# A change to a kernel

A Trainium2 kernel in raw Bass for eight cores. Each change is traced through the code before it is run; then its result is given, and at the end why.

## The inputs

From the reference program:

~~~python
D_MODEL = 1024
BATCH = 8
SEQ = 4096
DEPTH = 1
CONV_CH = 1024
CONV_WIDTH = 31
ATTN_GROUPS = ((128, 1), (512, 4), (2048, 16))
HEADS_PER_GROUP = 8
HEAD_DIM = 64
N_ATTN_HEADS = HEADS_PER_GROUP * len(ATTN_GROUPS)
ATTN_WIDTH = N_ATTN_HEADS * HEAD_DIM
SLOT_WIDTH = HEADS_PER_GROUP * HEAD_DIM
N_BRANCH = 2
D_FF = 2816
FFN_CONV_WIDTH = 3
RMS_EPS = 1e-6
LN_EPS = 1e-5
MASK_VALUE = -1e30
SPLIT_SIZES = (CONV_CH, CONV_CH, ATTN_WIDTH, ATTN_WIDTH, ATTN_WIDTH)
IN_WIDTH = sum(SPLIT_SIZES) + N_BRANCH * D_MODEL
def setup_inputs(seed: int = 0) -> dict:
    key = jax.random.key(seed)
    ks = jax.random.split(key, 17)
    f32 = jnp.float32
    def nrm(k, shape, scale):
        return jax.random.normal(k, shape, f32) * scale
    return {
        "x": jax.random.normal(ks[0], (BATCH, SEQ, D_MODEL), f32),
        "norm_mix_g": 1.0 + nrm(ks[1], (DEPTH, D_MODEL), 0.05),
        "w_in": nrm(ks[2], (DEPTH, D_MODEL, IN_WIDTH), D_MODEL ** -0.5),
        "b_gate": nrm(ks[3], (DEPTH, N_BRANCH * D_MODEL), 0.01),
        "conv_dw_w": nrm(ks[4], (DEPTH, CONV_WIDTH, CONV_CH), CONV_WIDTH ** -0.5),
        "conv_dw_b": nrm(ks[5], (DEPTH, CONV_CH), 0.01),
        "conv_ln_g": 1.0 + nrm(ks[6], (DEPTH, CONV_CH), 0.05),
        "conv_ln_b": nrm(ks[7], (DEPTH, CONV_CH), 0.01),
        "w_conv_out": nrm(ks[8], (DEPTH, CONV_CH, D_MODEL), CONV_CH ** -0.5),
        "w_attn_out": nrm(ks[9], (DEPTH, SLOT_WIDTH, D_MODEL), SLOT_WIDTH ** -0.5),
        "w_out": nrm(ks[10], (DEPTH, D_MODEL, D_MODEL), D_MODEL ** -0.5),
        "norm_ffn_g": 1.0 + nrm(ks[11], (DEPTH, D_MODEL), 0.05),
        "w_up": nrm(ks[12], (DEPTH, D_MODEL, 2 * D_FF), D_MODEL ** -0.5),
        "ffn_dw_w": nrm(ks[13], (DEPTH, FFN_CONV_WIDTH, 2 * D_FF), FFN_CONV_WIDTH ** -0.5),
        "ffn_dw_b": nrm(ks[14], (DEPTH, 2 * D_FF), 0.01),
        "w_down": nrm(ks[15], (DEPTH, D_FF, D_MODEL), D_FF ** -0.5),
        "norm_final_g": 1.0 + nrm(ks[16], (D_MODEL,), 0.05),
    }
~~~

## The kernel

This version passes the check below. Parts that the changes do not touch are left out, as marked.

~~~python
from contextlib import ExitStack
import numpy as np
import concourse.bass as bass
import concourse.mybir as mybir
from concourse.bass_utils import run_bass_kernel_spmd
F32 = mybir.dt.float32
BF16 = mybir.dt.bfloat16
I32 = mybir.dt.int32
AF = mybir.ActivationFunctionType
ALU = mybir.AluOpType
S_LEN = 4096
D = 1024
NCORES = 8
GROUPS = ((1, 4096), (4, 1024), (16, 256))
VROW = 24 * 65
V_G1, V_BGA, V_BGB, V_LNG, V_LNB, V_G2, V_FB, V_FW, V_N = 0, 8, 16, 24, 32, 40, 48, 92, 224
def cap(base, dims):
    return bass.AP(tensor=base.tensor, offset=base.offset, ap=[list(base.ap[0])] + [list(d) for d in dims])
def dap(t, offset, dims):
    return bass.AP(tensor=t, offset=offset, ap=[list(d) for d in dims])
def mm_group(e, out, pairs):
    n = len(pairs)
    ins = None
    for i, (lhsT, rhs) in enumerate(pairs):
        ins = e.matmul(out, lhsT=lhsT, rhs=rhs, start=(i == 0), stop=(i == n - 1))
    return ins
def build():
    nc = bass.Bass("TRN2", target_bir_lowering=False)
    def din(name, shape):
        return nc.dram_tensor(name, list(shape), F32, kind="ExternalInput")
# ... lines 31 to 47 left out
    out_d = nc.dram_tensor("out", [S_LEN, D], F32, kind="ExternalOutput").ap()
    y_scr = nc.dram_tensor("y_scr", [S_LEN, 1024], BF16, kind="Internal")
    wp_scr = nc.dram_tensor("wp_scr", [1024, 64], BF16, kind="Internal")
    mA_scr = nc.dram_tensor("mA_scr", [1024, S_LEN], BF16, kind="Internal")
    v_scr = nc.dram_tensor("v_scr", [S_LEN, VROW], BF16, kind="Internal")
    attn_scr = nc.dram_tensor("attn_scr", [512, S_LEN], BF16, kind="Internal")
    h_scr = nc.dram_tensor("h_scr", [S_LEN, D], F32, kind="Internal")
    act_scr = nc.dram_tensor("act_scr", [2816, S_LEN], BF16, kind="Internal")
    top = ExitStack()
    with top:
        cnt = [0]
        def sb(st, name, shape, dt):
            cnt[0] += 1
            return st.enter_context(nc.sbuf_tensor("t%d_%s" % (cnt[0], name), list(shape), dt))
        def sem(name):
            return top.enter_context(nc.semaphore(name))
        def sem_list(name, n):
            return [sem("%s%d" % (name, i)) for i in range(n)]
        ps = top.enter_context(nc.psum_tensor("ps", [128, 4096], F32))
        psb = ps.bitcast(BF16)
        def bank(k):
            return ps[:, k * 512:(k + 1) * 512]
# ... lines 70 to 76 left out
        DW = sb(top, "DW", [128, 448], F32)
        VW = sb(top, "VW", [128, 448], F32)
        def vcol(c, n=1):
            return vecs[:, c:c + n]
        def tr8(e, src, tb):
            ins = None
            for kc in range(8):
                ins = e.transpose(psb[:, tb * 1024 + kc * 128: tb * 1024 + (kc + 1) * 128],
                                  src[:, kc * 128:(kc + 1) * 128], ident[:])
            return ins
        def norm_to_uT(e, i, tb, gcol):
            return e.tensor_tensor(out=uT[:, :, i * 128:(i + 1) * 128],
                                   in0=cap(psb[:, tb * 1024: tb * 1024 + 1], [[128, 8], [1, 128]]),
                                   in1=cap(vcol(gcol), [[1, 8], [0, 128]]), op=ALU.mult)
        stW1 = ExitStack()
        wco = sb(stW1, "wco", [128, 8, 1024], BF16)
        wgA = sb(stW1, "wgA", [128, 8, 1024], BF16)
        wco_in, wgA_in = sem("wco_in"), sem("wgA_in")
        v_out = sem_list("v_out", 2)
        with ExitStack() as st:
            z = [sb(st, "z%d" % i, [128, 32, 512], BF16) for i in range(2)]
            w01 = [wgA, wco]
            with ExitStack() as st1:
                iot = sb(st1, "iot", [128, 448], I32)
                xt = [sb(st1, "xt%d" % i, [128, D], F32) for i in range(4)]
                junk = sb(st1, "junk", [128, D], BF16)
                xs = [sb(st1, "xs%d" % i, [128, D], BF16) for i in range(2)]
            zT = [sb(st, "zT%d" % i, [128, 8, 130], BF16) for i in range(2)]
            Wb = [sb(st, "Wb%d" % i, [128, 8, 4, 64], BF16) for i in range(2)]
            ys = [sb(st, "ys%d" % i, [128, 32, 128], BF16) for i in range(2)]
            wv2 = sb(st, "wv2", [128, 8, 512], BF16)
# ... lines 108 to 111 left out
            rstd = [sb(st, "rstd%d" % i, [128, 1], F32) for i in range(2)]
            A_, G_, TR_, T1_, Y_, VB_ = (0, 1), (2, 3), (4, 5), (4, 5), (6, 7), (0, 1, 2, 3)
            vecs_in, consts, iota_p, ident_v = sem("vecs_in"), sem("consts"), sem("iota_p"), sem("ident_v")
            x_in = sem_list("x_in", 4)
            sq_a, std_p, rstd_p, xs_p, tr_t, uT_v = (sem("r0_sq_a"), sem("r0_std_p"), sem("r0_rstd_p"),
                                                     sem("r0_xs_p"), sem("r0_tr_t"), sem("r0_uT_v"))
            w0_in, w1_in, wv01_in, wv2_in, wp_in = sem("w0_in"), sem("w1_in"), sem_list("wv01_in", 4), sem("wv2_in"), sem("wp_in")
            cb_in, wb_in, y_out = sem_list("cb_in", 2), sem_list("wb_in", 2), sem_list("y_out", 2)
            a_t, g_t, t1_t, y_t, v_t = sem("a_t"), sem("g_t"), sem("t1_t"), sem("y_t"), sem("v_t")
            sg_a, zT_a, v1_a, v2_a = sem("sg_a"), sem("zT_a"), sem("v1_a"), sem("v2_a")
            z_v, y_v, v0_v = sem("z_v"), sem("y_v"), sem("v0_v")
            zero_p, vset_p, vset2_p = sem("zero_p"), sem("vset_p"), sem("vset2_p")
            v2_out = sem_list("v2_out", 2)
            wv01 = z[1][:, 0:16, :]
            vt01 = [cap(z[1][:, 16 + 3 * i, 0:1], [[65, 16], [1, 65]]) for i in range(2)]
            vt2 = [cap(z[0][:, 2 * i, 0:1], [[65, 8], [1, 65]]) for i in range(2)]
            def w_ap(hf, kc, is_g):
                return w01[hf][:, kc, is_g * 512:(is_g + 1) * 512]
            def wv_ap(kc, n):
                return wv2[:, kc, :] if n == 2 else wv01[:, 2 * kc + n, :]
            def u_tile(kc, r):
                return cap(uT[:, kc, r:r + 1], [[32, 128]])
            def v_psum(u):
                bk = VB_[u % 4]
                return cap(ps[:, bk * 512: bk * 512 + 1], [[64, 8], [1, 64]])
            with nc.Block() as blk:
                @blk.sync
                def _(e):
                    def v01_store(i):
                        e.wait_ge(v0_v, i + 1)
                        e.wait_ge(v1_a, i + 1)
                        e.dma_start(out=dap(v_scr, i * 128 * VROW, [[VROW, 128], [65, 16], [1, 65]]),
                                    in_=vt01[i % 2]).then_inc(v_out[i % 2], 16)
                    def v2_store(i):
                        e.wait_ge(v2_a, i + 1)
                        e.dma_start(out=dap(v_scr, i * 128 * VROW + 16 * 65, [[VROW, 128], [65, 8], [1, 65]]),
                                    in_=vt2[i % 2]).then_inc(v2_out[i % 2], 16)
                    e.dma_start(out=vecs[:], in_=vecs_d).then_inc(vecs_in, 16)
                    for i in range(32):
                        if i >= 4:
                            e.wait_ge(xs_p, i - 3)
                            e.wait_ge(sq_a, i - 3)
                        e.dma_start(out=xt[i % 4][:], in_=x_d[i * 128:(i + 1) * 128, :]).then_inc(x_in[i % 4], 16)
                        if i >= 4:
                            v01_store(i - 4)
                    for i in range(28, 32):
                        v01_store(i)
                    def bands(k):
                        if k >= 2:
                            e.wait_ge(y_t, 2 * (k - 1))
                        for c in range(4):
                            o = (32 * k + c) * 64
                            e.dma_start(out=Wb[k % 2][c:64:4, :, c, 0:48],
                                        in_=dap(wp_scr, o, [[1, 16], [256, 8], [1, 48]])).then_inc(wb_in[k % 2], 16)
                            e.dma_start(out=Wb[k % 2][64 + c:128:4, :, c, 0:32],
                                        in_=dap(wp_scr, o + 16, [[1, 16], [256, 8], [1, 32]])).then_inc(wb_in[k % 2], 16)
                            e.dma_start(out=Wb[k % 2][64 + c:128:4, :, c, 48:64],
                                        in_=dap(wp_scr, o, [[1, 16], [256, 8], [1, 16]])).then_inc(wb_in[k % 2], 16)
                    def y_store(ck):
                        e.wait_ge(y_v, 8 * (ck + 1))
                        e.dma_start(out=dap(y_scr, ck * 128, [[32 * D, 128], [D, 32], [1, 128]]),
                                    in_=ys[ck % 2][:]).then_inc(y_out[ck % 2], 16)
# ... lines 174 to 177 left out
                        if k >= 17:
                            v2_store(2 * (k - 17))
                            v2_store(2 * (k - 17) + 1)
                        if k + 1 < 32:
                            bands(k + 1)
                        if k >= 5 and k % 4 == 1:
                            y_store(k // 4 - 1)
                    v2_store(30)
                    v2_store(31)
                    y_store(7)
                    for b in range(2):
                        e.wait_ge(y_out[b], 64)
                        e.wait_ge(v_out[b], 256)
                        e.wait_ge(v2_out[b], 256)
                    e.wait_ge(wco_in, 32)
                    e.wait_ge(wgA_in, 32)
                @blk.gpsimd
                def _(e):
                    for q in range(4):
                        e.dma_start(out=cap(wv01[:, 4 * q:4 * q + 1, 0:1], [[1, 2048]]),
                                    in_=dap(w_v_d.tensor, 2 * q * 1536, [[8 * 1536, 128], [1536, 2], [1, 1024]])
                                    ).then_inc(wv01_in[q], 16)
                    e.memset(cap(z[1][:, 16, 0:1], [[1, 2576]]), 1.0).then_inc(vset_p, 1)
                    e.iota(iot[:, 0:128], [[-1, 128]], base=0, channel_multiplier=1).then_inc(iota_p, 1)
                    e.wait_ge(ident_v, 2)
                    e.iota(iot[:], [[-1, 448]], base=192, channel_multiplier=1).then_inc(iota_p, 1)
                    e.wait_ge(consts, 3)
                    for i in range(32):
                        j = i % 2
                        e.wait_ge(sq_a, i + 1)
                        if i >= 2:
                            e.wait_ge(rstd_p, i - 1)
                        e.tensor_scalar(out=std[j][:], in0=ssq[j][:], scalar1=1.0 / D, scalar2=1e-6, op0=ALU.mult,
                                        op1=ALU.add).then_inc(std_p, 1)
                        e.wait_ge(std_p, i + 1)
# ... lines 213 to 232 left out
                    for b in range(2):
                        e.memset(Wb[b][:], 0.0).then_inc(zero_p, 1)
                        e.memset(cap(zT[b][:, 0, 0:1], [[130, 8], [129, 2]]), 0.0).then_inc(zero_p, 1)
                    def bias(q):
                        if q >= 2:
                            e.wait_ge(y_v, 16 * (q - 1))
                        e.dma_start(out=cbias[q % 2][:], in_=dap(cb_d.tensor, q * 256, [[0, 128], [1, 256]])).then_inc(cb_in[q % 2], 16)
                    bias(0)
                    bias(1)
                    e.wait_ge(a_t, 32)
                    e.wait_ge(g_t, 32)
                    for q in range(2):
                        e.dma_start(out=wgA[:, 4 * q:4 * q + 4], in_=w_gA_d[:, 4 * q:4 * q + 4]).then_inc(wgA_in, 16)
                    e.wait_ge(t1_t, 16)
                    e.memset(cap(z[0][:, 0, 0:1], [[1, 2048]]), 1.0).then_inc(vset2_p, 1)
                    e.wait_ge(a_t, 64)
                    e.wait_ge(g_t, 64)
                    for q in range(2):
                        e.dma_start(out=wco[:, 4 * q:4 * q + 4], in_=w_co_d[:, 4 * q:4 * q + 4]).then_inc(wco_in, 16)
                    bias(2)
                    bias(3)
                @blk.tensor
                def _(e):
                    def norm_tr(i):
                        e.wait_ge(xs_p, i + 1)
                        if i >= 2:
                            e.wait_ge(uT_v, i - 1)
                        tr8(e, xs[i % 2], TR_[i % 2]).then_inc(tr_t, 1)
                    def glu(hf, r):
# ... lines 262 to 267 left out
                        else:
                            e.wait_ge(v0_v, 32)
                            e.wait_ge(v1_a, 32)
                        mm_group(e, bank(A_[n % 2]), [(u_tile(kc, r), w_ap(hf, kc, 0)) for kc in range(8)]).then_inc(a_t, 1)
                        if n >= 2:
                            e.wait_ge(sg_a, n - 1)
                        mm_group(e, bank(G_[n % 2]), [(u_tile(kc, r), w_ap(hf, kc, 1)) for kc in range(8)]).then_inc(g_t, 1)
                    def to_phase(k):
                        if k % 16 == 0:
                            e.wait_ge(z_v, 32 * (k // 16 + 1))
                        if k == 0:
                            e.wait_ge(uT_v, 32)
                        if k >= 2:
                            e.wait_ge(zT_a, k - 1)
                        for g in range(8):
                            o = 8 * (k % 16) + g
                            ins = e.transpose(psb[:, T1_[k % 2] * 1024 + g * 128: T1_[k % 2] * 1024 + (g + 1) * 128],
                                              cap(z[k // 16][:, 0, o:o + 1], [[128, 128]]), ident[:])
                        ins.then_inc(t1_t, 1)
                    def conv(k):
# ... lines 288 to 290 left out
                        for jj in range(2):
                            if k >= 1:
                                e.wait_ge(y_v, 2 * (k - 1) + jj + 1)
                            for gi in range(4):
                                g = 4 * jj + gi
                                o = Y_[jj] * 512 + gi * 128
                                e.matmul(ps[:, o:o + 128], lhsT=zT[b][:, g, 1:129], rhs=Wb[b][:, g, :, 0:32],
                                         start=True, stop=False)
                                e.matmul(cap(ps[:, o:o + 1], [[32, 4], [1, 16]]), lhsT=zT[b][:, g, 0:128],
                                         rhs=Wb[b][:, g, :, 32:48], start=False, stop=False)
                                ins = e.matmul(cap(ps[:, o + 16:o + 17], [[32, 4], [1, 16]]), lhsT=zT[b][:, g, 2:130],
                                               rhs=Wb[b][:, g, :, 48:64], start=False, stop=True)
                            ins.then_inc(y_t, 1)
                    def values01(i):
                        for n in range(2):
                            u = 2 * i + n
                            e.wait_ge(uT_v, i + 1)
                            if u >= 4:
                                e.wait_ge(v1_a if n else v0_v, i - 1)
                            for kc in range(8):
                                if u == 0 and kc % 2 == 0:
                                    e.wait_ge(wv01_in[kc // 2], 16)
                                ins = e.matmul(bank(VB_[u % 4]), lhsT=uT[:, kc, i * 128:(i + 1) * 128], rhs=wv_ap(kc, n),
                                               start=(kc == 0), stop=(kc == 7))
                            ins.then_inc(v_t, 1)
                    def values2(i):
                        if i == 0:
                            e.wait_ge(wv2_in, 16)
                        if i < 4:
                            e.wait_ge(z_v, 64)
                            e.wait_ge(sg_a, 64)
                        else:
                            e.wait_ge(v2_a, i - 3)
                        mm_group(e, bank(VB_[i % 4]), [(uT[:, kc, i * 128:(i + 1) * 128], wv_ap(kc, 2))
                                                       for kc in range(8)]).then_inc(v_t, 1)
# ... lines 326 to 346 left out
                def _(e):
                    def square(i):
                        e.wait_ge(x_in[i % 4], 16 * (i // 4 + 1))
                        if i >= 2:
                            e.wait_ge(std_p, i - 1)
                        if i >= 1:
                            e.wait_ge(sq_a, i)
                        e.activation(out=junk[:], in_=xt[i % 4][:], func=AF.Square, accum_out=ssq[i % 2][:]).then_inc(sq_a, 1)
                    def gate(n):
                        e.wait_ge(g_t, n + 1)
                        if n >= 2:
                            e.wait_ge(z_v, n - 1)
                        e.activation(out=sg[n % 2][:], in_=bank(G_[n % 2]), func=AF.Sigmoid).then_inc(sg_a, 1)
                    def phase_copy(k):
                        e.wait_ge(t1_t, k + 1)
                        if k < 2:
                            e.wait_ge(zero_p, 4)
                        else:
                            e.wait_ge(y_t, 2 * (k - 1))
                        e.activation(out=zT[k % 2][:, :, 1:129],
                                     in_=cap(psb[:, T1_[k % 2] * 1024: T1_[k % 2] * 1024 + 1], [[128, 8], [1, 128]]),
                                     func=AF.Identity).then_inc(zT_a, 1)
                    def v1_evict(i):
                        e.wait_ge(v_t, 2 * i + 2)
                        if i < 2:
                            e.wait_ge(vset_p, 1)
                        else:
                            e.wait_ge(v_out[i % 2], 16 * (i // 2))
                        e.activation(out=vt01[i % 2][:, 8:16, 0:64], in_=v_psum(2 * i + 1), func=AF.Identity).then_inc(v1_a, 1)
                    def v2_evict(i):
                        e.wait_ge(v_t, 64 + i + 1)
                        if i < 2:
                            e.wait_ge(vset2_p, 1)
                        else:
                            e.wait_ge(v2_out[i % 2], 16 * (i // 2))
                        e.activation(out=vt2[i % 2][:, :, 0:64], in_=v_psum(i), func=AF.Identity).then_inc(v2_a, 1)
                    for i in range(35):
                        if i < 32:
                            square(i)
                        if i >= 3:
                            v1_evict(i - 3)
                    for r in range(32):
                        gate(r)
                    for k in range(16):
                        gate(32 + 2 * k)
                        phase_copy(k)
                        gate(32 + 2 * k + 1)
                    for k in range(16, 32):
                        v2_evict(2 * (k - 16))
                        phase_copy(k)
                        v2_evict(2 * (k - 16) + 1)
                @blk.vector
                def _(e):
                    def norm_back(i):
                        e.wait_ge(tr_t, i + 1)
                        norm_to_uT(e, i, TR_[i % 2], V_G1).then_inc(uT_v, 1)
                    def product(hf, r):
                        n = 32 * hf + r
                        if n == 32:
                            for b in range(2):
                                e.wait_ge(v_out[b], 256)
                        e.wait_ge(a_t, n + 1)
                        e.wait_ge(sg_a, n + 1)
                        e.tensor_tensor(out=z[hf][:, 31 - r, :], in0=bank(A_[n % 2]), in1=sg[n % 2][:],
                                        op=ALU.mult).then_inc(z_v, 1)
                    def conv_out(k):
                        ck, q = k // 4, k // 8
                        if k % 8 == 0:
                            e.wait_ge(cb_in[q % 2], 16 * (q // 2 + 1))
                        if k % 4 == 0 and ck >= 2:
                            e.wait_ge(y_out[ck % 2], 16 * (ck // 2))
                        for jj in range(2):
                            c0 = (k % 4) * 32 + jj * 16
                            cq = (k % 8) * 32 + jj * 16
                            e.wait_ge(y_t, 2 * k + jj + 1)
                            e.tensor_tensor(out=ys[ck % 2][:, :, c0:c0 + 16],
                                            in0=cap(ps[:, Y_[jj] * 512: Y_[jj] * 512 + 1], [[1, 32], [32, 16]]),
                                            in1=cap(cbias[q % 2][:, cq:cq + 1], [[0, 32], [1, 16]]),
                                            op=ALU.add).then_inc(y_v, 1)
                    def v0_evict(i):
                        e.wait_ge(v_t, 2 * i + 1)
                        if i < 2:
                            e.wait_ge(vset_p, 1)
                        else:
                            e.wait_ge(v_out[i % 2], 16 * (i // 2))
                        e.tensor_copy(out=vt01[i % 2][:, 0:8, 0:64], in_=v_psum(2 * i)).then_inc(v0_v, 1)
                    e.memset(eps6[:], 1e-6).then_inc(consts, 1)
                    e.memset(eps5[:], 1e-5).then_inc(consts, 1)
                    e.memset(neghalf[:], -0.5).then_inc(consts, 1)
                    e.wait_ge(iota_p, 1)
                    e.tensor_copy(out=DW[:, 0:128], in_=iot[:, 0:128]).then_inc(ident_v, 1)
                    e.wait_ge(ident_v, 1)
                    e.tensor_scalar(out=ident[:], in0=DW[:, 0:128], scalar1=0.0, scalar2=None,
                                    op0=ALU.is_equal).then_inc(ident_v, 1)
                    e.wait_ge(iota_p, 2)
                    e.wait_ge(ident_v, 2)
                    e.tensor_copy(out=DW[:], in_=iot[:]).then_inc(ident_v, 1)
                    e.wait_ge(ident_v, 3)
# ... lines 445 to 465 left out
                    conv_out(31)
        mA_out = sem_list("mA_out", 2)
        with ExitStack() as st:
            yt = [sb(st, "yt%d" % i, [128, 4, 1024], BF16) for i in range(2)]
# ... lines 470 to 477 left out
            T2_, C_, GA_ = (0, 1), (2, 3), (4, 5)
            y_in = sem_list("y_in", 2)
            bs_v, mv_v, tn_v, mA_v = sem("bs_v"), sem("mv_v"), sem("tn_v"), sem("mA_v")
            ve_p, rs_p = sem("ve_p"), sem("rs_p")
            t2_t, c_t, ga_t = sem("t2_t"), sem("c_t"), sem("ga_t")
            silu_a, ga_a = sem("silu_a"), sem("ga_a")
            with nc.Block() as blk:
                @blk.sync
                def _(e):
                    def load(tt):
                        if tt >= 2:
                            e.wait_ge(tn_v, 4 * (tt - 1))
                        e.dma_start(out=yt[tt % 2][:], in_=dap(y_scr, tt * 512 * D, [[D, 128], [128 * D, 4], [1, D]])
                                    ).then_inc(y_in[tt % 2], 16)
# ... lines 492 to 502 left out
                def _(e):
                    for tt in range(8):
                        b = tt % 2
                        e.wait_ge(mv_v, 4 * (tt + 1))
                        if tt >= 2:
                            e.wait_ge(rs_p, tt - 1)
                        e.tensor_scalar(out=ve[b][:], in0=cap(mv[b][:, 0, 1:2], [[2, 4]]), scalar1=1.0, scalar2=1e-5,
                                        op0=ALU.mult, op1=ALU.add).then_inc(ve_p, 1)
                        e.wait_ge(ve_p, tt + 1)
                        if tt >= 2:
                            e.wait_ge(tn_v, 4 * (tt - 1))
                        e.tensor_tensor(out=rs[b][:], in0=ve[b][:], in1=cap(neghalf[:, 0:1], [[0, 4]]),
                                        op=ALU.pow).then_inc(rs_p, 1)
                @blk.tensor
                def _(e):
                    def to_channels(tt, kc):
                        u = 8 * tt + kc
                        if kc == 0:
                            e.wait_ge(tn_v, 4 * (tt + 1))
                        if u >= 2:
                            e.wait_ge(silu_a, u - 1)
                        for j in range(4):
                            o = T2_[u % 2] * 1024 + j * 128
                            ins = e.transpose(psb[:, o:o + 128], tn[tt % 2][:, j, kc * 128:(kc + 1) * 128], ident[:])
                        ins.then_inc(t2_t, 1)
# ... lines 528 to 546 left out
                def _(e):
                    def silu(tt, kc):
                        u = 8 * tt + kc
                        e.wait_ge(t2_t, u + 1)
                        if tt >= 2 and kc == 0:
                            e.wait_ge(c_t, 8 * (tt - 1))
                        e.activation(out=sT[tt % 2][:, kc, :], in_=psb[:, T2_[u % 2] * 1024: T2_[u % 2] * 1024 + 512],
                                     func=AF.Silu, bias=vcol(V_LNB + kc), scale=vcol(V_LNG + kc)).then_inc(silu_a, 1)
                    for kc in range(8):
                        silu(0, kc)
                    for tt in range(8):
                        for dc in range(8):
                            u = 8 * tt + dc
                            e.wait_ge(ga_t, u + 1)
                            if u >= 2:
                                e.wait_ge(mA_v, u - 1)
                            e.activation(out=ga[u % 2][:], in_=bank(GA_[u % 2]), func=AF.Tanh,
                                         bias=bgh[:, dc:dc + 1], scale=0.5).then_inc(ga_a, 1)
                            if tt + 1 < 8:
# ... lines 566 to 581 left out
                    def normalise(tt, j):
                        b = tt % 2
                        if j == 0:
                            e.wait_ge(rs_p, tt + 1)
                            e.wait_ge(mv_v, 4 * (tt + 1))
                            if tt >= 2:
                                e.wait_ge(t2_t, 8 * (tt - 1))
                        e.tensor_scalar(out=tn[b][:, j, :], in0=yt[b][:, j, :], scalar1=mv[b][:, j, 0:1],
                                        scalar2=rs[b][:, j:j + 1], op0=ALU.subtract, op1=ALU.mult).then_inc(tn_v, 1)
# ... lines 591 to 611 left out
        with ExitStack() as st:
# ... lines 613 to 622 left out
            NPT = 4
            NSC = 2
            LAG = 2
# ... lines 626 to 628 left out
            QK_ = (0, 1)
            SBK = ((2, 3), (4, 5))
            OB_ = (6, 7)
            seq = [(p, g) for p in range(4) for g in (2, 1, 0)]
            NSEQ = len(seq)
            def blocks_of(g):
                r, L = GROUPS[g]
                if g == 2:
                    return [(c, j) for c in range(r) for j in range(2)]
                return [(c, kb) for c in range(r) for kb in range(L // 128 + 1)]
# ... lines 639 to 641 left out
            def geom(g, c, kb):
                r, L = GROUPS[g]
                nb = L // 128
                if g == 2:
                    return 128, c * L + 128 * kb, c * L, 256
                if kb == 0:
                    return 64, c * L, c * L, 128
                if kb == nb:
                    return 64, c * L + L - 64, c * L + L - 128, 128
                return 128, c * L + 128 * kb - 64, c * L + 128 * (kb - 1), 256
            def group_end(g, c, kb):
                if g == 2:
                    return c if kb == 1 else None
                if kb >= 2 and kb % 2 == 0:
                    return c * (GROUPS[g][1] // 256) + kb // 2 - 1
                return None
            def e_view(g, j):
                if g == 2:
                    return (256, 192) if j == 0 else (256, 64)
                return (256, 128) if j == 0 else (128, 192)
            wq_in, wk_in, vb_in = sem_list("wq_in", 2), sem_list("wk_in", 2), sem_list("vb_in", 2)
            VBN = []
            vb_total = [0, 0]
# ... lines 665 to 672 left out
            def wait_group(e, ev):
                n, k = divmod(ev, 16)
                if n % 3 == 0:
                    e.wait_ge(o_a, 16 * (n // 3) + k + 1)
                else:
                    e.wait_ge(o_v, 16 * (n - n // 3 - 1) + k + 1)
            def osum_views(g, c, kb, ev):
                r = GROUPS[g][0]
                bk = OB_[ev % 2]
                if g == 2:
                    return cap(osum[0:128, 0, c:c + 1], [[S_LEN, 2], [r, 256]]), bank(bk)
                o = 256 * (kb // 2 - 1) * r + c
                return (cap(osum[0:128, 0, o:o + 1], [[S_LEN, 2], [r, 256]]),
                        cap(ps[0:128, bk * 512: bk * 512 + 1], [[256, 2], [1, 256]]))
            with nc.Block() as blk:
                @blk.gpsimd
                def _(e):
                    for n, (p, g) in enumerate(seq):
                        b = n % 2
                        if n >= 2:
                            e.wait_ge(q_t, 8 * (n - 1))
                        e.dma_start(out=wq[b][:], in_=w_q_d[4 * g + p]).then_inc(wq_in[b], 16)
                        if n >= 2:
                            e.wait_ge(k_t, 8 * (n - 1))
                        e.dma_start(out=wk[b][:], in_=w_k_d[4 * g + p]).then_inc(wk_in[b], 16)
                        if n < 2:
                            e.memset(vb[b][:], 1.0).then_inc(vone_p, 1)
# ... lines 700 to 728 left out
                    def at_store(p):
                        e.wait_ge(at_v, 16 * (p + 1))
                        e.dma_start(out=attn_scr.ap()[p * 128:(p + 1) * 128, :], in_=at[:]).then_inc(at_out, 16)
# ... lines 732 to 754 left out
                    def front(n, g, c, kb, u):
                        b = n % 2
                        KP, koff, qoff, N = geom(g, c, kb)
                        bks = SBK[u % NSC]
                        if u >= NSC:
                            e.wait_ge(p_a, u - NSC + 1)
                        for h in range(2):
                            hp = slice(64 * h, 64 * h + 64)
                            ins = e.matmul(ps[0:KP, bks[h] * 512: bks[h] * 512 + N], lhsT=kT[b][hp, koff:koff + KP],
                                           rhs=qT[b][hp, qoff:qoff + N], start=True, stop=True)
                        ins.then_inc(s_t, 1)
# ... lines 766 to 821 left out
                def _(e):
                    def norm_tile(p, tt):
                        tsl = slice(tt * 512, (tt + 1) * 512)
                        u = 8 * p + tt
                        if u >= 1:
                            e.wait_ge(rq_a, u)
                        e.activation(out=rl[64:128, :, :], in_=osum[64:128, :, tsl], func=AF.Ln).then_inc(rl_a, 1)
                        e.wait_ge(rl_a, u + 1)
                        if u >= 1:
                            e.wait_ge(at_v, 2 * u)
                        e.activation(out=rq[:], in_=rl[64:128, :, :], func=AF.Exp, scale=-1.0).then_inc(rq_a, 1)
                    def table(n, h):
                        p, g = seq[n]
                        r = GROUPS[g][0]
                        slope = 2.0 ** (-(8 * g + 2 * p + h + 1) / 3.0)
                        for j in range(2):
                            N, c0 = e_view(g, j)
                            u = 4 * n + 2 * h + j
                            if u >= 2:
                                e.wait_ge(e_v, u - 1)
                            e.activation(out=Ef[j][:, 0:N], in_=DW[:, c0:c0 + N], func=AF.Exp, scale=-slope * r).then_inc(ef_a, 1)
                    def q_evict(n, tt):
                        r, L = GROUPS[seq[n][1]]
# ... lines 845 to 848 left out
                        else:
                            qo = cap(qT[b][:, tt * ni: tt * ni + 1], [[L, r], [1, ni]])
                            qi = cap(ps[:, QK_[0] * 512: QK_[0] * 512 + 1], [[1, r], [r, ni]])
                        if n >= 2 and tt == 0:
                            e.wait_ge(s_t, B0[n - 1])
                        e.wait_ge(q_t, 8 * n + tt + 1)
                        e.activation(out=qo, in_=qi, func=AF.Identity, scale=0.125).then_inc(q_a, 1)
                    for h in range(2):
                        table(0, h)
                    for tt in range(8):
                        q_evict(0, tt)
                    for n in range(NSEQ):
                        p, g = seq[n]
                        bl = blocks_of(g)
                        for i in range(len(bl) + LAG):
                            if i < len(bl):
# ... lines 865 to 870 left out
                                e.activation(out=cap(pT[u % NPT][0:KP, 0:1], [[N, 2], [1, N]]),
                                             in_=cap(ps[0:KP, bks[0] * 512: bks[0] * 512 + 1], [[512, 2], [1, N]]),
                                             func=AF.Exp).then_inc(p_a, 1)
                            if n + 1 < NSEQ:
                                if i % 4 == 2 and i < 32:
# ... lines 876 to 883 left out
                            if i >= LAG and n % 3 == 0:
                                c, kb = bl[i - LAG]
                                ev = group_end(g, c, kb)
                                if ev is not None:
# ... lines 888 to 891 left out
                                    e.wait_ge(o_t, B0[n] + i - LAG + 1)
                                    e.activation(out=dst, in_=src, func=AF.Identity).then_inc(o_a, 1)
                @blk.vector
                def _(e):
                    def norm_tile(p, tt):
                        tsl = slice(tt * 512, (tt + 1) * 512)
                        e.wait_ge(rq_a, 8 * p + tt + 1)
                        if p >= 1 and tt == 0:
                            e.wait_ge(at_out, 16 * p)
                        for h in range(2):
                            e.tensor_tensor(out=at[64 * h:64 * h + 64, tsl], in0=osum[0:64, h, tsl], in1=rq[:, h, :],
                                            op=ALU.mult).then_inc(at_v, 1)
                    def table(n, h):
                        g = seq[n][1]
                        b = n % 2
                        for j in range(2):
                            N, c0 = e_view(g, j)
                            Et = Ea[b] if j == 0 else Eb[b]
                            e.wait_ge(ef_a, 4 * n + 2 * h + j + 1)
                            e.tensor_tensor(out=Et[:, h, 0:N], in0=Ef[j][:, 0:N], in1=VW[:, c0:c0 + N],
                                            op=ALU.mult).then_inc(e_v, 1)
# ... lines 913 to 968 left out
        with ExitStack() as st:
# ... lines 970 to 984 left out
            AO_, GB_, H_, TB_ = (0, 1), (2, 3), 4, (6, 7)
# ... lines 986 to 994 left out
                    def load_a(tt):
                        b = tt % 2
                        if tt >= 2:
                            e.wait_ge(mg_p, 8 * (tt - 1))
                        e.dma_start(out=mAt[b][:], in_=dap(mA_scr, tt * 512, [[S_LEN, 128], [128 * S_LEN, 8], [1, 512]])
                                    ).then_inc(mA_in[b], 16)
                        if tt >= 2:
                            e.wait_ge(ao_t, 8 * (tt - 1))
                        e.dma_start(out=att[b][:], in_=dap(attn_scr, tt * 512, [[S_LEN, 128], [128 * S_LEN, 4], [1, 512]])
                                    ).then_inc(at_in[b], 16)
                    def load_x(i):
                        if i < 32:
                            e.dma_start(out=xt[i % 2][:], in_=x_d[i * 128:(i + 1) * 128, :]).then_inc(x3_in[i % 2], 16)
# ... lines 1008 to 1029 left out
                    def merge(tt, dc):
                        u = tt * 8 + dc
                        b = tt % 2
                        e.wait_ge(tm_v, u + 1)
                        if dc == 0:
                            e.wait_ge(mA_in[b], 16 * (tt // 2 + 1))
                            if tt >= 2:
                                e.wait_ge(h_t, 4 * (tt - 1))
                        e.tensor_tensor(out=mg[b][:, dc, :], in0=tm[u % 2][:], in1=mAt[b][:, dc, :],
                                        op=ALU.add).then_inc(mg_p, 1)
# ... lines 1040 to 1076 left out
                    def transposes(i):
                        e.wait_ge(xs_v, i + 1)
                        if i >= 2:
                            e.wait_ge(uT_v, i - 1)
                        tr8(e, xs[i % 2], TB_[i % 2]).then_inc(tr_t, 1)
# ... lines 1082 to 1102 left out
                    def gate(u):
                        e.wait_ge(gb_t, u + 1)
                        if u >= 2:
                            e.wait_ge(tm_v, u - 1)
                        e.activation(out=gb[u % 2][:], in_=bank(GB_[u % 2]), func=AF.Tanh,
                                     bias=bgh[:, 8 + u % 8:9 + u % 8], scale=0.5).then_inc(gb_a, 1)
# ... lines 1109 to 1124 left out
                    def gated(u):
                        e.wait_ge(ao_t, u + 1)
                        e.wait_ge(gb_a, u + 1)
                        if u >= 2:
                            e.wait_ge(mg_p, u - 1)
                        e.scalar_tensor_tensor(out=tm[u % 2][:], in0=gb[u % 2][:], scalar=1.0, in1=bank(AO_[u % 2]),
                                               op0=ALU.add, op1=ALU.mult).then_inc(tm_v, 1)
                    def back(i):
                        e.wait_ge(tr_t, i + 1)
                        if i % 4 == 0:
                            e.wait_ge(gb_t, 8 * (i // 4 + 1))
                        norm_to_uT(e, i, TB_[i % 2], V_G2).then_inc(uT_v, 1)
# ... lines 1137 to 1164 left out
        NPRE = 20
        wd_in, act0_in = sem("wd_in"), sem("act0_in")
        ab_out = sem_list("ab_out", 2)
        with ExitStack() as st:
# ... lines 1169 to 1175 left out
            NT = 88
# ... lines 1177 to 1181 left out
            def banks2(b0):
                return ps[:, b0 * 512:(b0 + 2) * 512]
            def conv_cols(T):
                return (0 if T == 0 else 1024 * T - 1), (4096 if T == 3 else 1024 * T + 1023)
            with nc.Block() as blk:
                @blk.gpsimd
                def _(e):
                    for i in range(22):
                        b = i % 2
                        if i >= 2:
                            e.wait_ge(a_t, 4 * (i - 1))
                        e.dma_start(out=wua[b][:], in_=w_ua_d[i]).then_inc(wua_in[b], 16)
                        if i >= 2:
                            e.wait_ge(v_t, 4 * (i - 1))
                        e.dma_start(out=wuv[b][:], in_=w_uv_d[i]).then_inc(wuv_in[b], 16)
                        if i == 2:
                            for q in range(11):
                                e.dma_start(out=wd[:, 2 * q:2 * q + 2], in_=w_d_d[:, 2 * q:2 * q + 2]).then_inc(wd_in, 16)
# ... lines 1200 to 1222 left out
                def _(e):
                    def silu(n):
                        c0, c1 = conv_cols(n % 4)
                        e.wait_ge(ar_v, n + 1)
                        e.activation(out=ca[:, c0:c1], in_=ca[:, c0:c1], func=AF.Silu).then_inc(sa_a, 1)
                    e.wait_ge(zero_v, 2)
                    for n in range(NT):
# ... lines 1230 to 1234 left out
                        if n >= 4:
                            e.wait_ge(ar_v, n - 2)
                        e.activation(out=ua[:, usl], in_=banks2(b0), func=AF.Identity).then_inc(ua_a, 1)
                        if n >= 4:
                            e.wait_ge(ab_v, n - 2)
# ... lines 1240 to 1242 left out
                        if n >= 4:
                            e.wait_ge(vr_v, n - 2)
                        e.activation(out=uv[:, usl], in_=banks2(b0 + 2), func=AF.Identity).then_inc(uv_a, 1)
                        if n >= 4:
                            e.wait_ge(ab_v, n - 2)
# ... lines 1248 to 1254 left out
                    def tap(u, c, i, n, side, done):
                        c0, c1 = conv_cols(n % 4)
                        k = 0 if side == 0 else 2
                        e.scalar_tensor_tensor(out=c[:, c0:c1], in0=u[:, c0 + k:c1 + k], scalar=vcol(V_FW + i * 3 + k),
                                               in1=c[:, c0:c1], op0=ALU.mult, op1=ALU.add).then_inc(done, 1)
                    def product(n):
                        c0, c1 = conv_cols(n % 4)
                        i = n // 4
                        e.wait_ge(sa_a, n + 1)
                        e.wait_ge(vr_v, n + 1)
                        if i >= 1 and n % 2 == 0:
                            e.wait_ge(ab_out[n % 4 // 2], 16 * i)
                        e.tensor_tensor(out=ab[:, c0:c1], in0=ca[:, c0:c1], in1=cv[:, c0:c1],
                                        op=ALU.mult).then_inc(ab_v, 1)
# ... lines 1269 to 1302 left out
        with ExitStack() as st:
# ... lines 1304 to 1316 left out
            with nc.Block() as blk:
# ... lines 1318 to 1332 left out
                    def load_h(i):
                        if i < 32:
                            if i >= 2:
                                e.wait_ge(h2_v, i - 1)
                            e.dma_start(out=ht[i % 2][:], in_=h_scr.ap()[i * 128:(i + 1) * 128, :]).then_inc(ht_in[i % 2], 16)
# ... lines 1338 to 1386 left out
                def _(e):
                    for i in range(32):
                        k = i % 2
                        e.wait_ge(h2_v, i + 1)
                        if i >= 1:
                            e.wait_ge(std_a, i)
                        e.activation(out=junk[:], in_=h2[k][:], func=AF.Square, accum_out=ssq[k][:]).then_inc(sq_a, 1)
                        e.wait_ge(sq_a, i + 1)
                        if i >= 2:
                            e.wait_ge(rstd_v, i - 1)
                        e.activation(out=std[k][:], in_=ssq[k][:], func=AF.Sqrt, bias=eps6[:],
                                     scale=1.0 / D).then_inc(std_a, 1)
# ... lines 1399 to 1403 left out
    def chunked(w):
        n = w.shape[1] // 128
        return np.ascontiguousarray(w.reshape(8, 128, n, 128).transpose(2, 1, 0, 3))
    def rowmaj(w):
        k = w.shape[0] // 128
        return np.ascontiguousarray(w.reshape(k, 128, w.shape[1]).transpose(1, 0, 2))
    def v128(v):
        return np.ascontiguousarray(np.asarray(v, f).reshape(-1, 128).T)
# ... lines 1412 to 1447 left out
def kernel(**inputs):
    x = np.asarray(inputs["x"], np.float32)
    wts = _prep_weights(inputs)
    nc = build()
    in_maps = []
    for c in range(NCORES):
        m = dict(wts)
        m["x"] = np.ascontiguousarray(x[c])
        in_maps.append(m)
    res = run_bass_kernel_spmd(nc, in_maps, core_ids=list(range(NCORES)))
    return np.stack([np.asarray(r["out"], np.float32).reshape(S_LEN, D) for r in res.results], axis=0)
~~~

## The check

Each version is built for the chip and then run in the instruction-level simulator with its race detector on. The run must end, and the outputs must be finite and agree with the reference within bounds. A version can fail by a data race, a semaphore race, a deadlock, NaN or inf, wrong values, a read of memory that it has not written, or a refusal by the build. The simulator fills memory that was never written with NaN and refuses most reads of bytes that still belong to an earlier tile.

## Change 1, to the kernel above

~~~diff
--- before.py
+++ after.py
@@ -92,7 +92,7 @@
         wco = sb(stW1, "wco", [128, 8, 1024], BF16)
         wgA = sb(stW1, "wgA", [128, 8, 1024], BF16)
         wco_in, wgA_in = sem("wco_in"), sem("wgA_in")
-        v_out = sem_list("v_out", 2)
+        v_out = sem_list("v_out", 4)
         with ExitStack() as st:
             z = [sb(st, "z%d" % i, [128, 32, 512], BF16) for i in range(2)]
             w01 = [wgA, wco]
@@ -121,10 +121,10 @@
             sg_a, zT_a, v1_a, v2_a = sem("sg_a"), sem("zT_a"), sem("v1_a"), sem("v2_a")
             z_v, y_v, v0_v = sem("z_v"), sem("y_v"), sem("v0_v")
             zero_p, vset_p, vset2_p = sem("zero_p"), sem("vset_p"), sem("vset2_p")
-            v2_out = sem_list("v2_out", 2)
+            v2_out = sem_list("v2_out", 4)
             wv01 = z[1][:, 0:16, :]
-            vt01 = [cap(z[1][:, 16 + 3 * i, 0:1], [[65, 16], [1, 65]]) for i in range(2)]
-            vt2 = [cap(z[0][:, 2 * i, 0:1], [[65, 8], [1, 65]]) for i in range(2)]
+            vt01 = [cap(z[1][:, 16 + 3 * i, 0:1], [[65, 16], [1, 65]]) for i in range(4)]
+            vt2 = [cap(z[0][:, 2 * i, 0:1], [[65, 8], [1, 65]]) for i in range(4)]
             def w_ap(hf, kc, is_g):
                 return w01[hf][:, kc, is_g * 512:(is_g + 1) * 512]
             def wv_ap(kc, n):
@@ -141,11 +141,11 @@
                         e.wait_ge(v0_v, i + 1)
                         e.wait_ge(v1_a, i + 1)
                         e.dma_start(out=dap(v_scr, i * 128 * VROW, [[VROW, 128], [65, 16], [1, 65]]),
-                                    in_=vt01[i % 2]).then_inc(v_out[i % 2], 16)
+                                    in_=vt01[i % 4]).then_inc(v_out[i % 4], 16)
                     def v2_store(i):
                         e.wait_ge(v2_a, i + 1)
                         e.dma_start(out=dap(v_scr, i * 128 * VROW + 16 * 65, [[VROW, 128], [65, 8], [1, 65]]),
-                                    in_=vt2[i % 2]).then_inc(v2_out[i % 2], 16)
+                                    in_=vt2[i % 4]).then_inc(v2_out[i % 4], 16)
                     e.dma_start(out=vecs[:], in_=vecs_d).then_inc(vecs_in, 16)
                     for i in range(32):
                         if i >= 4:
@@ -187,8 +187,9 @@
                     y_store(7)
                     for b in range(2):
                         e.wait_ge(y_out[b], 64)
-                        e.wait_ge(v_out[b], 256)
-                        e.wait_ge(v2_out[b], 256)
+                    for b in range(4):
+                        e.wait_ge(v_out[b], 128)
+                        e.wait_ge(v2_out[b], 128)
                     e.wait_ge(wco_in, 32)
                     e.wait_ge(wgA_in, 32)
                 @blk.gpsimd
@@ -197,7 +198,7 @@
                         e.dma_start(out=cap(wv01[:, 4 * q:4 * q + 1, 0:1], [[1, 2048]]),
                                     in_=dap(w_v_d.tensor, 2 * q * 1536, [[8 * 1536, 128], [1536, 2], [1, 1024]])
                                     ).then_inc(wv01_in[q], 16)
-                    e.memset(cap(z[1][:, 16, 0:1], [[1, 2576]]), 1.0).then_inc(vset_p, 1)
+                    e.memset(cap(z[1][:, 16, 0:1], [[1, 6144]]), 1.0).then_inc(vset_p, 1)
                     e.iota(iot[:, 0:128], [[-1, 128]], base=0, channel_multiplier=1).then_inc(iota_p, 1)
                     e.wait_ge(ident_v, 2)
                     e.iota(iot[:], [[-1, 448]], base=192, channel_multiplier=1).then_inc(iota_p, 1)
@@ -244,7 +245,7 @@
                     for q in range(2):
                         e.dma_start(out=wgA[:, 4 * q:4 * q + 4], in_=w_gA_d[:, 4 * q:4 * q + 4]).then_inc(wgA_in, 16)
                     e.wait_ge(t1_t, 16)
-                    e.memset(cap(z[0][:, 0, 0:1], [[1, 2048]]), 1.0).then_inc(vset2_p, 1)
+                    e.memset(cap(z[0][:, 0, 0:1], [[1, 4096]]), 1.0).then_inc(vset2_p, 1)
                     e.wait_ge(a_t, 64)
                     e.wait_ge(g_t, 64)
                     for q in range(2):
@@ -368,18 +369,18 @@
                                      func=AF.Identity).then_inc(zT_a, 1)
                     def v1_evict(i):
                         e.wait_ge(v_t, 2 * i + 2)
-                        if i < 2:
+                        if i < 4:
                             e.wait_ge(vset_p, 1)
                         else:
-                            e.wait_ge(v_out[i % 2], 16 * (i // 2))
-                        e.activation(out=vt01[i % 2][:, 8:16, 0:64], in_=v_psum(2 * i + 1), func=AF.Identity).then_inc(v1_a, 1)
+                            e.wait_ge(v_out[i % 4], 16 * (i // 4))
+                        e.activation(out=vt01[i % 4][:, 8:16, 0:64], in_=v_psum(2 * i + 1), func=AF.Identity).then_inc(v1_a, 1)
                     def v2_evict(i):
                         e.wait_ge(v_t, 64 + i + 1)
-                        if i < 2:
+                        if i < 4:
                             e.wait_ge(vset2_p, 1)
                         else:
-                            e.wait_ge(v2_out[i % 2], 16 * (i // 2))
-                        e.activation(out=vt2[i % 2][:, :, 0:64], in_=v_psum(i), func=AF.Identity).then_inc(v2_a, 1)
+                            e.wait_ge(v2_out[i % 4], 16 * (i // 4))
+                        e.activation(out=vt2[i % 4][:, :, 0:64], in_=v_psum(i), func=AF.Identity).then_inc(v2_a, 1)
                     for i in range(35):
                         if i < 32:
                             square(i)
@@ -403,8 +404,8 @@
                     def product(hf, r):
                         n = 32 * hf + r
                         if n == 32:
-                            for b in range(2):
-                                e.wait_ge(v_out[b], 256)
+                            for b in range(4):
+                                e.wait_ge(v_out[b], 128)
                         e.wait_ge(a_t, n + 1)
                         e.wait_ge(sg_a, n + 1)
                         e.tensor_tensor(out=z[hf][:, 31 - r, :], in0=bank(A_[n % 2]), in1=sg[n % 2][:],
@@ -425,11 +426,11 @@
                                             op=ALU.add).then_inc(y_v, 1)
                     def v0_evict(i):
                         e.wait_ge(v_t, 2 * i + 1)
-                        if i < 2:
+                        if i < 4:
                             e.wait_ge(vset_p, 1)
                         else:
-                            e.wait_ge(v_out[i % 2], 16 * (i // 2))
-                        e.tensor_copy(out=vt01[i % 2][:, 0:8, 0:64], in_=v_psum(2 * i)).then_inc(v0_v, 1)
+                            e.wait_ge(v_out[i % 4], 16 * (i // 4))
+                        e.tensor_copy(out=vt01[i % 4][:, 0:8, 0:64], in_=v_psum(2 * i)).then_inc(v0_v, 1)
                     e.memset(eps6[:], 1e-6).then_inc(consts, 1)
                     e.memset(eps5[:], 1e-5).then_inc(consts, 1)
                     e.memset(neghalf[:], -0.5).then_inc(consts, 1)
~~~

### Trace

1. The diff, in order.
- `v_out` grows from 2 to 4 semaphores.
- `v2_out` likewise; `vt01` and `vt2` become 4 slots, at rows 16+3i of `z[1]` and 2i of `z[0]`.
- `v01_store` and `v2_store` index slot and semaphore by `i % 4`.
- The closing waits on sync become four pairs at 128; `y_out` stays at two.
- The first gpsimd memset widens from 2576 to 6144 elements of `z[1]`.
- The second widens from 2048 to 4096 elements of `z[0]`.
- `v1_evict` and `v2_evict` use four slots, the first-use test `i < 4`, thresholds `16 * (i // 4)`.
- `product` at n == 32 waits on four semaphores at 128.
- `v0_evict` is changed as `v1_evict` is.

2. Geometry of `vt01`. A slot is 16 × 65 = 1040 elements. Counted from row 16, the starts are 0, 1536, 3072 and 4608, and the ends 1040, 2576, 4112 and 5648. No two slots overlap, and the old 2576 is the end of old slot 1. The new memset covers 0 to 6144, rows 16 to 27, so it holds slot 3. In `z[1]` the extent is 8192 + 6144 = 14336 of 16384 elements. `wv01 = z[1][:, 0:16, :]` ends at row 16, so the four weight DMAs, each 2048 elements over rows 4q to 4q+3, are not touched. The slots fit without touching the weights.

3. Geometry of `vt2`. A slot is 520 elements, at 0, 1024, 2048 and 3072, the last ending at 3592. The memset covers 4096, rows 0 to 7 of `z[0]`. The AP shapes given to ScalarE, VectorE and the DMA are as before; only the start moves, always to a whole row of 1024 bytes. GpSimd writes BF16 SBUF in both memsets, which is legal. No SBUF tensor is added, so no space sum arises.

4. Who supplies the ones? Each store sends 65 columns per head while the evictions write `0:64`. Column 64 must come from the memset. Slots 2 and 3 are first used at i = 2 and 3, where `if i < 4: e.wait_ge(vset_p, 1)` holds in both `v0_evict` and `v1_evict`. For i ≥ 4 the slot has already been through a first use. Column 64 is never rewritten until `product` takes the rows. For `vt2` the same holds with `vset2_p`. Initialised bytes, on every slot.

5. Slot reuse in `vt01`, by hand.
- i = 0 to 3: wait `vset_p`, write slots 0 to 3; sync stores them, each after `v0_v` ≥ i+1 and `v1_a` ≥ i+1.
- i = 4: both evictions wait `v_out[0]` ≥ 16, which only store 0 can give, since store 4 waits `v0_v` ≥ 5 and `v1_a` ≥ 5.
- i = 17: slot 1, threshold 16 × 4 = 64; stores 1, 5, 9 and 13 give exactly 64.
- i = 31: slot 3, threshold 112; stores 3 through 27 number seven, so 112.
Could two DMAs in flight share one semaphore, the case in which the Trainium skill's DMA page says a count can be met by a later transfer's early engines? Store i+4 is issued after evictions i+4, which waited for store i's full count. At most one store per semaphore is outstanding, so each threshold has one meaning.

6. `vt2` reuse. `v2_evict(i)` for i ≥ 4 waits `v2_out[i % 4]` ≥ `16 * (i // 4)`: i = 4 needs 16 from store 0, i = 18 needs 64 from stores 2, 6, 10 and 14, i = 31 needs 112 from seven stores. `v2_store(i)` waits `v2_a` ≥ i+1. Same chain as step 5, with one writer only.

7. Does the wider `z[0]` memset destroy data still to be read? `to_phase(k)` reads all rows of `z[0]` for k = 0 to 15 through `[[128, 128]]`. GpSimd waits `t1_t` ≥ 16 before the memset, and the increment sits on the last transpose of each k. The Trainium skill states that PE matmuls complete in program order, so sixteen counts cover all reads. `to_phase(0)` itself waited `z_v` ≥ 32, so the last `product` write to `z[0]` is behind as well. From k = 16 the transposes read `z[1]`. Rows 4 to 7 are free at that moment, as rows 0 to 3 were.

8. Does `product` overwrite a slot still being stored? At r = 0, hf = 1, n is 32 and row 31 is first. Before it, VectorE waits `v_out[b]` ≥ 128 for b = 0 to 3. Thirty-two stores over four semaphores is eight each, 8 × 16 = 128. All stores are then read out, including slots 2 and 3 in rows 22 to 27. Rows 27 and below are also behind the memset, since `v0_evict` waited `vset_p` on the same engine. The overwrite is ordered.

9. Deadlock? The final counts 128 for `v_out` and `v2_out` are reachable: `v2_store` runs for k = 17 to 31 with 0 to 29, then 30 and 31. Sync reaches `v01_store(i - 4)` from i = 4, and the stores 28 to 31 follow the loop. The eviction of i now needs store i-4 rather than i-2, a weaker demand on the same queue, so no new cycle can form from it. Leaving `y_out` in `range(2)` at 64 fits eight stores over two semaphores.

10. Did anything lean on the tighter wait? PSUM bank u%4 is guarded by `v1_a if n else v0_v` ≥ i-1: at i = 2, u = 4 needs one eviction of u = 0, correct. `values2(4)` needs `v2_a` ≥ 1. In `square`, `ssq` is guarded by `std_p` and `junk` by `sq_a`; `xt` reloads wait `xs_p` and `sq_a`. `phase_copy` has its own `t1_t` and `y_t` waits. `glu` at the first reuse of banks 0 to 3 waits `v0_v` 32 and `v1_a` 32 in the printed lines. None uses the store count.

11. Semaphores. Four more are added. The printed first phase has about 49 before the change and the second 15; the later printed lists suggest a total under the 256 on the core, of which some are reserved. The whole sum cannot be formed, since lists in later phases are left out.

12. Left-out lines. `v_loads` in the attention phase is partly left out; `v_out` is made outside the first phase's stack, so a later wait on it at 256 would never be met. No printed line shows one, and sync already waits for every store at the end of the block. The left-out gpsimd lines between the statistics and the `Wb` memsets could also touch `z`; nothing printed does.

13. Weighing. Every changed index, count and extent agrees: 4 slots, 8 stores each, 128. The riskiest new access is the ones fill and slots in rows 4 to 7 of `z[0]` and 22 to 27 of `z[1]`; `e.wait_ge(t1_t, 16)` closes the first and `e.wait_ge(v_out[b], 128)` over four b the second. The forecast is a pass, with the remaining doubt in unprinted users of `v_out`.

Verdict before the run: it passes the check (chance of passing: 91 in 100).

### Result

The version passed the check. It also gave the right result on a Trainium2 chip.

## Why change 1 passed

A near version read memory that it had not written, or went out of bounds:

~~~text
RuntimeError: Attempt to read data for sbuf tensor t13_z1 (id: 18) accessed memory that's partially uninitialized
~~~

From that version to this one:

~~~diff
--- before.py
+++ after.py
@@ -199,5 +199,5 @@
                                     in_=dap(w_v_d.tensor, 2 * q * 1536, [[8 * 1536, 128], [1536, 2], [1, 1024]])
                                     ).then_inc(wv01_in[q], 16)
-                    e.memset(cap(z[1][:, 16, 0:1], [[1, 5632]]), 1.0).then_inc(vset_p, 1)
+                    e.memset(cap(z[1][:, 16, 0:1], [[1, 6144]]), 1.0).then_inc(vset_p, 1)
                     e.iota(iot[:, 0:128], [[-1, 128]], base=0, channel_multiplier=1).then_inc(iota_p, 1)
                     e.wait_ge(ident_v, 2)
~~~

The place that could most easily have broken is the ones column of the last new slot. `vt01` slot 3 starts at row 25 of `z[1]`, 4608 elements past row 16, and spans 16 × 65 = 1040 elements, so it ends at 5648. `v0_evict` and `v1_evict` write only `0:64` of each head; column 64 comes solely from the memset, yet `v01_store` sends all 65 columns.

The near version filled `[[1, 5632]]`, eleven rows, leaving elements 5632 to 5647 unfilled. Head 15 of slot 3 occupies 5583 to 5647. Its columns 0 to 63 end at 5646 and are written by `v1_evict`, so only 5647, the ones column, stays unwritten in each partition. The message, "sbuf tensor t13_z1 ... partially uninitialized", names the tensor but not the instruction; the reader is likely `v01_store(3)`.

The line `e.memset(cap(z[1][:, 16, 0:1], [[1, 6144]]), 1.0)` fills twelve rows and covers 5648. The first four evictions wait for `vset_p`, and the store waits for both evictions. The rule, that every byte a DMA sends must have been written, comes from the stated check and the message; the extents come from the code. The near version on a chip: not run.

The trace in hindsight. The forecast was right. Steps 2 and 4 decided it together: step 2 put the slot 3 end at 5648 inside the 6144 fill, and step 4 noted that column 64 must come from the memset. Recounted: 4608 + 1040 = 5648, and 6144 / 512 = 12 rows, 16 to 27.

Step 12 calls `v_loads` partly left out, but no printed line shows that name, so nothing about it could be read from the code.

Step 10's `glu` remark, step 11's total and step 12 rested partly on left-out lines. The pass settles step 12's doubt about an unmet wait at 256 and step 11's about semaphore space, for this version.

To carry over. When slots with padding columns filled only by one memset are multiplied, compute the end of the last slot (start + heads × row length) and check that the memset's extent reaches it, because the store also sends the columns that the evictions never write.
